# A change to a kernel

A Trainium2 kernel in Tile. Each change is traced through the code before it is run; then its result is given, and at the end why.

## The inputs

From the reference program:

~~~python
D_MODEL = 1024
BATCH = 1
SEQ = 512
DEPTH = 2
DEC_BATCH = 1
DEC_SEQ = 32
PAST_LEN = 512
CHUNK = 64
D_CONV = 1024
CONV_W = 3
N_HEADS = 16
QK_NOPE = 64
QK_ROPE = 32
V_HEAD = 64
Q_LORA = 384
KV_LORA = 256
D_FF = 2816
ROPE_THETA = 10000.0
EPS = 1e-6
Q_BLOCK = 128
ATTN_SCALE = (QK_NOPE + QK_ROPE) ** -0.5
NEG_INF = -1e30
D_IN = 3 * D_CONV + Q_LORA + KV_LORA + QK_ROPE + 2 * D_MODEL
kernel_name = "hybrid_shortconv_mla_stream_step"
_drawn_inputs = setup_inputs
def setup_inputs(seed: int = 0) -> dict:
    key = jax.random.key(seed)
    ks = jax.random.split(key, 24)
    f32 = jnp.float32
    def nrm(k, shape, scale):
        return jax.random.normal(k, shape, f32) * scale
    def gain(k, n):
        return 1.0 + 0.05 * jax.random.normal(k, (DEPTH, n), f32)
    return {
        "x_prompt": nrm(ks[0], (BATCH, SEQ, D_MODEL), 1.0),
        "x_sample": nrm(ks[1], (DEC_BATCH, DEC_SEQ, D_MODEL), 1.0),
        "state_conv": nrm(ks[2], (DEPTH, DEC_BATCH, CONV_W - 1, D_CONV), 1.0),
        "cache_ckv": nrm(ks[3], (DEPTH, DEC_BATCH, PAST_LEN, KV_LORA), 1.0),
        "cache_krope": nrm(ks[4], (DEPTH, DEC_BATCH, PAST_LEN, QK_ROPE), 1.0),
        "w_in": nrm(ks[5], (DEPTH, D_MODEL, D_IN), D_MODEL ** -0.5),
        "norm_attn_pre": gain(ks[6], D_MODEL),
        "norm_attn_post": gain(ks[7], D_MODEL),
        "norm_q": gain(ks[8], Q_LORA),
        "norm_kv": gain(ks[9], KV_LORA),
        "w_uq": nrm(ks[10], (DEPTH, Q_LORA, N_HEADS * (QK_NOPE + QK_ROPE)), Q_LORA ** -0.5),
        "w_ukv": nrm(ks[11], (DEPTH, KV_LORA, N_HEADS * (QK_NOPE + V_HEAD)), KV_LORA ** -0.5),
        "conv_w": nrm(ks[12], (DEPTH, CONV_W, D_CONV), CONV_W ** -0.5),
        "w_conv_out": nrm(ks[13], (DEPTH, D_CONV, D_MODEL), D_CONV ** -0.5),
        "w_attn_out": nrm(ks[14], (DEPTH, N_HEADS * V_HEAD, D_MODEL), (N_HEADS * V_HEAD) ** -0.5),
        "w_merge": nrm(ks[15], (DEPTH, D_MODEL, D_MODEL), D_MODEL ** -0.5),
        "norm_ffn_pre": gain(ks[16], D_MODEL),
        "norm_ffn_post": gain(ks[17], D_MODEL),
        "w_gate_up": nrm(ks[18], (DEPTH, D_MODEL, 2 * D_FF), D_MODEL ** -0.5),
        "w_down": nrm(ks[19], (DEPTH, D_FF, D_MODEL), D_FF ** -0.5),
    }
def setup_inputs(seed=0):
    import zlib
    import numpy as np
    out = dict(_drawn_inputs(seed))
    spreads = {}
    factors = {'norm_q': 7.212}
    for name, (base, spread) in spreads.items():
        noise = np.random.default_rng([zlib.crc32(name.encode()), seed]).standard_normal(out[name].shape)
        drawn = base * np.exp(spread * noise) if base else spread * noise
        out[name] = __import__('jax').numpy.asarray(drawn.astype(out[name].dtype))
    for name, factor in factors.items():
        out[name] = (out[name] * factor).astype(out[name].dtype)
    return out
~~~

## The kernel

This version passes the check below. Parts that the changes do not touch are left out, as marked.

~~~python
from contextlib import ExitStack
import concourse.bass as bass
import concourse.tile as tile
from concourse import mybir
from concourse._compat import with_exitstack
F32 = mybir.dt.float32
F32R = mybir.dt.float32r
I32 = mybir.dt.int32
AF = mybir.ActivationFunctionType
ALU = mybir.AluOpType
AX = mybir.AxisListType
P = 128
NL = 2
T = 544
TH = 272
NP = 512
NS = 32
PB = NP - TH
NC = 8
FFC = 22
EPS = 1e-6
QSCALE2 = 96.0
GO = {"attn_pre": 0, "attn_post": 8, "ffn_pre": 16, "ffn_post": 24, "q": 32, "kv": 35, "conv": 37}
NG = 61
VEC = {mybir.EngineType.DVE, mybir.EngineType.Activation}
TB3 = (0, 128, 144)
SHUF = [(i + 16) % 32 for i in range(32)]
# ... lines 28 to 52 left out
):
    nc = tc.nc
    pe, dve, act, pool = nc.tensor, nc.vector, nc.scalar, nc.gpsimd
    const = ctx.enter_context(tc.tile_pool(name="const", bufs=1))
    rawp = ctx.enter_context(tc.tile_pool(name="rawp", bufs=1))
    wp = ctx.enter_context(tc.tile_pool(name="wp", bufs=1))
    bp = ctx.enter_context(tc.tile_pool(name="bp", bufs=17))
    tp = ctx.enter_context(tc.tile_pool(name="tp", bufs=6))
    sp = ctx.enter_context(tc.tile_pool(name="sp", bufs=6))
    psp = ctx.enter_context(tc.tile_pool(name="psp", bufs=1, space=bass.MemoryType.PSUM))
    dramp = ctx.enter_context(tc.tile_pool(name="dramp", bufs=1, space=bass.MemoryType.DRAM))
    uid = [0]
    def nm(s):
        uid[0] += 1
        return f"{s}_{uid[0]}"
    def blk(shape, dt=F32, s="b"):
        return bp.tile(shape, dt, tag="b", name=nm(s))
    def tmp(shape, dt=F32, s="t"):
        return tp.tile(shape, dt, tag="t", name=nm(s))
    def small(shape, dt=F32, s="s"):
        return sp.tile(shape, dt, tag="s", name=nm(s))
    def tiny(shape, s="y"):
        return sp.tile(shape, F32, tag="y", name=nm(s), bufs=16)
    wide = [False]
    turn = [0]
    cnt = {}
    def ring(key, n):
        cnt[key] = cnt.get(key, -1) + 1
        return f"{key}{cnt[key] % n}"
    def bank(tag):
        t = ring(tag, {"d": 3, "s": 2, "t": 2, "v": 1}[tag])
        return psp.tile([P, 512], F32, tag=t, name=nm("ps_" + t))
    def psd(n=512):
        tag = "d"
        if wide[0]:
            tag = "dstdstd"[turn[0] % 7]
            turn[0] += 1
        return bank(tag)[:, :n]
    def f32(ap):
        return ap.bitcast(F32)
    ident = const.tile([P, P], F32, name="ident")
    ones = const.tile([P, P], F32, name="ones")
    cosT = const.tile([P, T], F32, name="cosT")
    sinT = const.tile([P, T], F32, name="sinT")
    gn = const.tile([P, NL, NG], F32, name="gn")
    histt = const.tile([P, NL, NC, 2], F32, name="histt")
    nc.scalar.dma_start(gn, gains)
    dve.memset(ones, 1.0)
    act.activation(tiny([P, 1]), ones[:, 0:1], AF.Square)
    x_mid = [dramp.tile([2, P, NC, TH], F32, name=f"x_mid{l}") for l in range(NL)]
    x_end = dramp.tile([2, P, NC, TH], F32, name="x_end")
    def g(l, key, c):
        return gn[:, l, GO[key] + c : GO[key] + c + 1]
    def split(hi, lo, src, eng_hi=None):
        act.copy(hi, src)
        dve.tensor_sub(lo, src, f32(hi))
    def raw_tile(spare=False):
        return blk([P, 1024], F32, "raw") if spare else rawp.tile([P, 1024], F32, tag=ring("raw", 2), name=nm("raw"))
    def w_tile(big):
        return blk([P, 2, 1024], F32R, "w") if big else wp.tile([P, 2, 1024], F32R, tag=ring("w", 3), name=nm("w"))
    def prep(src, width, big=False, spare=False):
        raw, w = raw_tile(spare), w_tile(big)
        nc.sync.dma_start(raw[:, :width], src)
        split(w[:, 0, :width], w[:, 1, :width], raw[:, :width])
        return w
    pre = {}
    def fetch(key, *args):
        if key not in pre:
            pre[key] = prep(*args)
    def take(key, *args):
        return pre.pop(key) if key in pre else prep(*args)
    feed, loaded, free, now = [], [], [0], [0]
    def load_next():
        key, src, width, gate = feed.pop(0)
        raw = raw_tile()
        nc.sync.dma_start(raw[:, :width], src)
        loaded.append((key, raw, width, gate, now[0]))
    def split_next():
        key, raw, width, gate, _ = loaded.pop(0)
        w = w_tile(gate is not None)
        split(w[:, 0, :width], w[:, 1, :width], raw[:, :width])
        pre[key] = w
        if gate is None:
            free[0] -= 1
    def tick():
        now[0] += 1
        if loaded and loaded[0][4] <= now[0] - 2 and (loaded[0][3]() if loaded[0][3] is not None else free[0] > 0):
            split_next()
        if feed and len(loaded) < 2:
            load_next()
    def claim(key):
        while key not in pre:
            if not loaded:
                load_next()
            split_next()
        return pre.pop(key)
    def mm3(ps, whi, wlo, xhi, xlo, first, last):
        pe.matmul(ps, lhsT=wlo, rhs=xhi, start=first, stop=False)
        pe.matmul(ps, lhsT=whi, rhs=xlo, start=False, stop=False)
        pe.matmul(ps, lhsT=whi, rhs=xhi, start=False, stop=last)
    def dense(ps, w, rhs, nk, off=0, k0=0, first=True, last=True):
        for k in range(nk):
            o = off + k * P
            mm3(ps, w[:, 0, o : o + P], w[:, 1, o : o + P], rhs[0][:, k0 + k, :], rhs[1][:, k0 + k, :],
                first and k == 0, last and k == nk - 1)
            if chains and (k % 4 == 3 or k == nk - 1):
                step()
    chains = []
    def step():
        with tc.high_priority(offset=100):
            for ch in list(chains):
                if next(ch, 0) == 0:
                    chains.remove(ch)
    def drain():
        while chains:
            step()
    class Acc:
        def __init__(self):
            self.t = None
            self.q = []
        def square(self, src):
            sq = small([P, TH], s="sq")
            act.activation(sq, src, AF.Square)
            self.q.append(sq)
        def merge(self):
            sq = self.q.pop(0)
            if self.t is None:
                self.t = sq
            else:
                n = small([P, TH], s="acc")
                dve.tensor_add(n, self.t, sq)
                self.t = n
        def add(self, src):
            self.square(src)
            self.merge()
    def rsqrt_cols(accs):
        n = 3 * len(accs)
        ps = psd(n)
        v = tiny([P, 12], "v")[:, :n]
        for i, (acc, scale, eps) in enumerate(accs):
            for b, o in enumerate(TB3):
                pe.matmul(ps[:, 3 * i + b : 3 * i + b + 1], lhsT=acc.t[:, o : o + P], rhs=ones[:, 0:1], start=True, stop=True)
        for i, (acc, scale, eps) in enumerate(accs):
            dve.tensor_scalar(v[:, 3 * i : 3 * i + 3], ps[:, 3 * i : 3 * i + 3], scale, eps, op0=ALU.mult, op1=ALU.add)
# ... lines 197 to 206 left out
        dve.scalar_tensor_tensor(y, t, 0.5625, y, op0=ALU.add, op1=ALU.mult)
        return [y[:, 3 * i : 3 * i + 3] for i in range(len(accs))]
    def bcast(y, tag="v"):
        ps = bank(tag)[:, :TH]
        for b, o in enumerate(TB3):
            pe.transpose(ps[:, o : o + P], y[:, b : b + 1].to_broadcast([P, P]), ident)
        return ps
    FS = 1.0 / (NC * P)
    def stages(n, *fs):
        for t in range(n + len(fs) - 1):
            for d, f in enumerate(fs):
                if 0 <= t - d < n:
                    f(t - d)
    NW = NC // 2
    def pair(t, c):
        return t[:, 2 * c : 2 * c + 2, :]
    def wide_r(r):
        return r.unsqueeze(1).to_broadcast([P, 2, TH])
    class Acc2:
        def __init__(self):
            self.q = []
            self.w = None
            self.t = None
        def square(self, src):
            sq = tmp([P, 2, TH], s="sqw")
            act.activation(sq, src, AF.Square)
            self.q.append(sq)
        def merge(self):
            sq = self.q.pop(0)
            if self.w is None:
                self.w = sq
            else:
                dve.tensor_add(self.w, self.w, sq)
        def fold(self):
            self.t = small([P, TH], s="acc")
            dve.tensor_add(self.t, self.w[:, 0, :], self.w[:, 1, :])
    def norm_split(l, key, src, r):
        hi = blk([P, NC, TH], F32R, "hh")
        lo = blk([P, NC, TH], F32R, "hl")
        t = {}
        def scale(c):
            t[c] = tmp([P, 2, TH], s="hf")
            dve.tensor_mul(t[c], pair(src, c), wide_r(r))
            for e in range(2):
                act.mul(hi[:, 2 * c + e, :], t[c][:, e, :], g(l, key, 2 * c + e))
        def low(c):
            for e in range(2):
                cc = 2 * c + e
                dve.scalar_tensor_tensor(lo[:, cc, :], t[c][:, e, :], g(l, key, cc), f32(hi[:, cc, :]),
                                         op0=ALU.mult, op1=ALU.subtract)
        stages(NW, scale, low)
        return hi, lo
    def post_chain(pre_l, pre_key, m, acc, xb, x_dst, gaps, hf, full=None, raw=None, scales=None, keep=None):
        def pause(i):
            for _ in range(gaps[i]):
                yield
# ... lines 263 to 266 left out
        acc2 = Acc2()
        if raw is not None:
            hi = blk([P, NC, TH], F32R, "gh")
            lo = blk([P, NC, TH], F32R, "gl")
        def scale(c):
            dve.tensor_mul(pair(m, c), pair(m, c), wide_r(r))
        def resid(c):
            dve.tensor_add(pair(xb, c), pair(m, c), pair(xb, c))
            (nc.scalar if pre_key is None else nc.gpsimd).dma_start(pair(x_dst, c), pair(xb, c))
            if pre_key is None:
                return
            if raw is not None:
                for k in (2 * c, 2 * c + 1):
                    act.mul(hi[:, k, :], xb[:, k, :], g(pre_l, pre_key, k))
            else:
                acc2.square(pair(xb, c))
        def low(c):
            for k in (2 * c, 2 * c + 1):
                dve.scalar_tensor_tensor(lo[:, k, :], xb[:, k, :], g(pre_l, pre_key, k), f32(hi[:, k, :]),
                                         op0=ALU.mult, op1=ALU.subtract)
            acc2.square(pair(xb, c))
        if pre_key is None:
            stages(NW, scale, resid)
            return
        fs = (scale, resid) + (() if raw is None else (low,)) + (lambda c: acc2.merge(),)
        for t in range(NW + len(fs) - 1):
            for i, f in enumerate(fs):
                if 0 <= t - i < NW:
                    f(t - i)
            yield from pause(4)
        acc2.fold()
        if raw is not None:
            raw[hf] = hi, lo
        yield from pause(2)
        d = rsqrt_cols([(acc2, FS, EPS)])[0]
        yield from pause(3)
        r = bcast(d)
        if raw is not None:
            if keep is not None:
                keep[hf] = xb
            t, r = r, scales[0][:, hf, :]
            act.copy(r, t)
            scales[1].add(hf)
            yield from pause(5)
        if full is not None:
            full[hf] = norm_split(pre_l, pre_key, xb, r)
    class P1Src:
        def __init__(self, a, b):
            self.s = a, b
        def __contains__(self, hf):
            return hf in self.s[hf]
        def __getitem__(self, hf):
            return self.s[hf][hf]
    def first_chain(hf, raw, rr, full):
        xb = blk([P, NC, TH], F32, "x0")
        hi = blk([P, NC, TH], F32R, "gh")
        lo = blk([P, NC, TH], F32R, "gl")
        raw[hf] = hi, lo
        acc = Acc2()
        def load(q):
            nc.sync.dma_start(pair(xb, q), pair(x0[hf], q))
        def scale(q):
            for c in (2 * q, 2 * q + 1):
                act.mul(hi[:, c, :], xb[:, c, :], g(0, "attn_pre", c))
                dve.scalar_tensor_tensor(lo[:, c, :], xb[:, c, :], g(0, "attn_pre", c), f32(hi[:, c, :]),
                                         op0=ALU.mult, op1=ALU.subtract)
# ... lines 333 to 346 left out
    def rope_apply(xr):
        sh = tmp([P, T], s="sh")
        dve.stream_shuffle(sh, xr, SHUF)
        dve.tensor_mul(sh, sh, sinT)
        dve.tensor_mul(xr, xr, cosT)
        dve.tensor_add(xr, xr, sh)
    h, raws = {}, {}
    wide[0] = True
    rr = tmp([P, 2, TH], s="rr")
    (load_a, scale_a, norm_a), (load_b, scale_b, norm_b) = [first_chain(hf, raws, rr, h) for hf in range(2)]
    with tc.manual_schedule(engines=VEC):
        raw, w = raw_tile(True), w_tile(False)
        for q in range(NW):
            s = slice(256 * q, 256 * q + 256)
            load_a(q)
            nc.sync.dma_start(raw[:, s], w_in[0, 0, :, s])
            scale_a(q)
            split(w[:, 0, s], w[:, 1, s], raw[:, s])
        pre[("in", 0, 0)] = w
        fetch(("in", 0, 1), w_in[0, 1], 1024, False, True)
        next(norm_a)
        fetch(("in", 0, 2), w_in[0, 2], 1024)
        for q in range(NW):
            load_b(q)
    nc.sync.dma_start(ident, ident_d)
    nc.sync.dma_start(histt, hist)
    H = (0, 2, 3, 4, 6, 9, 10, 12, 14)
    F = (3, 3, 0, 2, 0)
    GM = ((1, 3, 8, 9, 0, 0), (7, 2, 10, 6, 0, 0))
    GD = ((1, 3, 5, 3, 0, 0), (2, 3, 7, 4, 1, 4))
    for l in range(NL):
        wide[0] = True
        def win_tiles(ms, run=1, src=None):
            src = h if src is None else src
            ms = list(ms)
            for a in range(0, len(ms), run):
                ws = {}
                for hf in range(2):
                    for m in ms[a : a + run]:
                        if m not in ws:
                            ws[m] = claim(("in", l, m)) if run > 1 and l > 0 else take(("in", l, m), w_in[l, m], 1024)
                        while hf not in src:
                            step()
                        ps = psd(TH)
                        dense(ps, ws[m], src[hf], NC)
                        yield m, hf, ps
        def gate_u(ue, cs, hf, ps):
            if hf == 0:
                dve.tensor_mul(ue[:, 2 : 2 + TH], cs[0], ps)
            else:
                dve.tensor_mul(ue[:, 2 + TH : 2 + NP], cs[1][:, :PB], ps[:, :PB])
                dve.tensor_mul(ue[:, NP + 4 :], cs[1][:, PB:], ps[:, PB:])
# ... lines 399 to 401 left out
        acck = [Acc(), Acc()]
        first = [{}, {}]
        ue0 = tmp([P, NP + NS + 4], s="ue")
        def p1_evict(m, hf, ps):
            scaled = l == 0 or hf == 1
            if m == 6:
                first[0][hf] = small([P, TH], s="cs")
                if scaled:
                    dve.tensor_mul(first[0][hf], ps, rr[:, hf, :])
                    dve.tensor_mul(first[0][hf], first[0][hf], rr[:, hf, :])
                else:
                    act.copy(first[0][hf], ps)
            elif m == 7:
                gate_u(ue0, first[0], hf, ps)
            else:
                dst = lat[hf][:, m, :] if m < 5 else kr[:, hf * TH : (hf + 1) * TH]
# ... lines 418 to 424 left out
        def qk_norms(hf):
            qk[hf], qk[2 + hf] = rsqrt_cols([(acck[hf], 1.0 / 256, EPS), (accq[hf], QSCALE2 / 384, EPS * QSCALE2)])
        if l == 0:
            pend = []
            def evict(n):
                for _ in range(n):
                    p1_evict(*pend.pop(0))
            after = {
                (0, 0): lambda: w3(3),
# ... lines 434 to 447 left out
            def w3(m):
                if m == 5:
                    nc.sync.dma_start(cosT, rope[0])
                    nc.sync.dma_start(sinT, rope[1])
                fetch(("in", 0, m), w_in[0, m], 1024, True, m in (4, 5))
            with tc.manual_schedule(engines=VEC):
                for m, hf, ps in win_tiles(range(8), 8, raws):
                    pend.append((m, hf, ps))
                    if (m, hf) in after:
                        after[(m, hf)]()
        else:
            pend = []
            for m, hf, ps in win_tiles(range(8), 8, P1Src(h, raws)):
                pend.append((m, hf, ps))
                if hf == 0 or hf in sready:
                    while pend:
                        p1_evict(*pend.pop(0))
                tick()
                if (m, hf) == (2, 1):
                    qk_norms(0)
                if (m, hf) == (6, 1):
                    qk_norms(1)
            while 1 not in h:
                step()
            while loaded:
                split_next()
            vec.__exit__(None, None, None)
        wide[0] = False
        slot = [blk([P, 4, NP], F32R, f"slot{i}") for i in range(2)]
        mrow = (96, 32)
# ... lines 478 to 483 left out
        qsn = const.tile([P, 8, 64], F32, tag="qsn", name=nm("qsn"))
        pool.memset(qsn, 0.0)
        z = [blk([P, NC, TH], F32, "z") for _ in range(2)]
        ncv = const.tile([P, NC, 4], F32, name=f"ncv{l}")
        def conv_units():
            for i in range(NC):
# ... lines 490 to 504 left out
                L = NP + NS + 2
# ... lines 506 to 519 left out
        def gate_units():
            for hf in range(2):
                tg[hf] = blk([P, NC, TH], F32, "tg")
            for m in range(NC):
                wg = prep(w_in[l, 30 + m], 1024)
                for hf in range(2):
                    ps = psd(TH)
                    dense(ps, wg, h[hf], NC)
                    act.copy(tg[hf][:, m, :], ps)
                    yield
        def chain_units():
            yield from conv_units()
            yield from gate_units()
        du = chain_units()
        def fill(n=1):
            for _ in range(n):
                next(du, None)
# ... lines 537 to 540 left out
        for hf in range(2):
# ... lines 542 to 546 left out
        for hf in range(2):
            r = bcast(qk[2 + hf], "t")
            q_ = blk([P, 2, 3, TH], F32R, "qn")
            for k in range(3):
                t = small([P, TH], s="qf")
                dve.scalar_tensor_tensor(t, lat[hf][:, k, :], g(l, "q", k), r, op0=ALU.mult, op1=ALU.mult)
                split(q_[:, 0, k, :], q_[:, 1, k, :], t)
            qn.append((q_[:, 0], q_[:, 1]))
        nc.gpsimd.dma_start(ckv_out[l], cf)
        rope_apply(kr)
# ... lines 557 to 562 left out
        cns = const.tile([NS, 2, 256], F32R, tag="cns", name=nm("cns"))
# ... lines 564 to 574 left out
        TB = {(0, 1): (0, 0), (0, 0): (0, 256), (1, 0): (1, 0), (1, 1): (1, 256), (1, 2): (2, 256), (1, 3): (2, 0)}
        vs = {}
        def attn_group(r):
            wa = prep(w_a[l, r, :, 0:384], 384)
            xr = tmp([P, T], s="xr")
            for hf in range(2):
                ps = psd(TH)
                dense(ps, wa, qn[hf], 3)
                act.copy(xr[:, hf * TH : (hf + 1) * TH], ps)
            rope_apply(xr)
            split(rh, rl, xr[:, :NP])
            for i in range(4):
                s = slice(32 * i, 32 * i + 32)
                split(qbd[s, 0, r, s], qbd[s, 1, r, s], xr[s, NP:])
# ... lines 589 to 618 left out
        def prep_q(j):
            for hf in range(2):
                ps = psd(TH)
                dense(ps, wbs[j], qn[hf], 3)
                n = TH if hf == 0 else PB
                for i in range(2):
                    s = slice(64 * i, 64 * i + 64)
                    split(slot[i][s, 0, hf * TH : hf * TH + n], slot[i][s, 1, hf * TH : hf * TH + n], ps[s, :n])
                    if hf == 1:
                        act.copy(qsn[s, j, 32 * i : 32 * i + 32], ps[s, PB:])
        probs = {}
        last_exp = [None]
        def attn_s(k, qt):
# ... lines 632 to 635 left out
            q = slice(qt * P, qt * P + P)
            mm3(ps[:, :n], sl[:, 0, q], sl[:, 1, q], sl[:, 2, :n], sl[:, 3, :n], True, True)
            mx = tiny([P, 1])
            dve.tensor_reduce(mx, ps[:, :nk], axis=AX.X, op=ALU.max, negate=True)
            pr = tmp([P, NP], s="pr")
            sm = tiny([P, 1])
# ... lines 642 to 646 left out
        TP = (((1, 1, 1), (2, 0, 0), (3, 1, 0)),
              ((0, 2, 0), (1, 3, 0), (2, 2, 1), (3, 3, 1)),
              ((1, 3, 3), (2, 2, 2), (3, 3, 2)))
        def attn_t(b):
            pt = bank("t")
            for o, qt, kt in TP[b]:
                pe.transpose(pt[:, o * P : o * P + P], probs[qt][:, kt * P : kt * P + P], ident)
            o = 0 if b == 1 else P
            split(pth[:, b, o:], ptl[:, b, o:], pt[:, o:])
        def attn_pv(k):
# ... lines 657 to 660 left out
            for qp in range(2):
                nkt = 2 + 2 * qp
                for kt in range(nkt):
                    b, o = TB[(qp, kt)]
                    both = v[:, kt, a : a + 2, :]
                    out = pv[:, qp * 256 : qp * 256 + 256]
                    pe.matmul(out, lhsT=both, rhs=ptl[:, b, o : o + 256], start=kt == 0, stop=False)
                    pe.matmul(out, lhsT=both, rhs=pth[:, b, o : o + 256], start=False, stop=kt == nkt - 1)
            s, low = slice(64 * i, 64 * i + 64), slice(64 - 64 * i, P - 64 * i)
            rest = tmp([P, NP], s="rest")
# ... lines 671 to 680 left out
        for k in range(16):
# ... lines 682 to 690 left out
            attn_t(0)
            if k % 4 == 0 and k > 0:
                attn_v(k // 4)
            if k % 2 == 1 and k < 15:
                prep_k(k // 2 + 1)
            if k % 4 == 2 and k < 14:
                attn_group(k // 4 + 1)
            fill()
            attn_t(1)
            attn_t(2)
            if k % 2 == 1 and k < 15:
                prep_q(k // 2 + 1)
            if k in H:
# ... lines 704 to 708 left out
        for src, dst in ((ckv_t, ct[:, :, :, :NP]), (ckv_n, cn)):
            raw = rawp.tile([P, 1024], F32, tag=ring("raw", 2), name=nm("raw"))
            nc.sync.dma_start(raw, src[l])
            rr = raw.rearrange("p (a b) -> p a b", a=2 if src is ckv_t else 4)
            split(dst[:, 0], dst[:, 1], rr)
        act.copy(ct[:, :, :, NP:], f32(c[:, :, :, NP:]))
        qcs, prs, ptss = {}, {}, {}
        def smp_q(hh):
            uk = rawp.tile([P, 4, 256], F32, tag=ring("raw", 2), name=nm("uk"))
            nc.sync.dma_start(uk, w_ukt[l, hh])
            qc = blk([P, 2, 2, 256], F32R, "qc")
            for m in range(2):
                ps = psd(256)
                for j in range(4):
                    pe.matmul(ps[:, j * 64 : j * 64 + 64], lhsT=uk[:, j, m * P : m * P + P],
                              rhs=qsn[:, 4 * hh + j, :], start=True, stop=True)
                split(qc[:, 0, m, :], qc[:, 1, m, :], ps)
            qcs[hh] = qc
        def smp_s(hh, gi):
# ... lines 728 to 731 left out
            for n0 in (0, TH):
                ps = bank("s")[:, :TH]
                ns = slice(n0, n0 + TH)
                for k in range(2):
                    mm3(ps, qc[:, 0, k, gg], qc[:, 1, k, gg], ct[:, 0, k, ns], ct[:, 1, k, ns], k == 0, False)
                mm3(ps, qbd[:, 0, 2 * hh + gi], qbd[:, 1, 2 * hh + gi], krs[:, 0, ns], krs[:, 1, ns], False, True)
                mx = tiny([P, 1])
                dve.tensor_reduce(mx, ps, axis=AX.X, op=ALU.max, negate=True)
                mxs.append(mx)
                pss.append(ps)
            mx = tiny([P, 1])
            dve.tensor_tensor(mx, mxs[0], mxs[1], op=ALU.min)
            for i, n0 in enumerate((0, TH)):
                sm = tiny([P, 1])
                last_exp[0] = act.activation(pr[:, n0 : n0 + TH], pss[i], AF.Exp, bias=mx, accum_out=sm)
                sms.append(sm)
            sm = tiny([P, 1])
            dve.tensor_add(sm, sms[0], sms[1])
# ... lines 750 to 768 left out
        def smp_c(hh):
            pts, pte = ptss[hh]
            cx = tmp([P, 2, 256], s="cx")
            for m in range(2):
                ps = psd(256)
                mo = slice(m * P, m * P + P)
                for kt in range(4):
                    mm3(ps, cn[:, 0, kt, mo], cn[:, 1, kt, mo], pts[:, 0, kt, :], pts[:, 1, kt, :], kt == 0, False)
                mm3(ps, cns[:, 0, mo], cns[:, 1, mo], pte[:, 0, :], pte[:, 1, :], False, True)
                act.copy(cx[:, m, :], ps)
            cxs[hh] = cx
        def smp_v(hh):
            uv = rawp.tile([P, 2, 512], F32, tag=ring("raw", 2), name=nm("uv"))
            nc.sync.dma_start(uv, w_uv[l, hh])
            ps = psd(256)
            for j in range(4):
                for m in range(2):
                    pe.matmul(ps[:, j * 64 : j * 64 + 64], lhsT=uv[:, m, j * P : j * P + P],
                              rhs=cxs[hh][:, m, j * 64 : j * 64 + 64], start=m == 0, stop=m == 1)
            p4 = ps.rearrange("p (j i q) -> p j i q", j=4, i=2)
            for i in range(2):
                s = slice(64 * i, 64 * i + 64)
                act.copy(at[1][s, 4 * hh : 4 * hh + 4, PB:], p4[s, :, i, :])
        def expand(src, dst):
            for hf in range(2):
                hi = blk([P, NC, TH], F32R, "xh")
                lo = blk([P, NC, TH], F32R, "xl")
                for q in range(4):
                    s = slice(2 * q, 2 * q + 2)
                    split(hi[:, s, :], lo[:, s, :], src[hf][:, s, :])
                dst.append((hi, lo))
        zz, aa = [], []
        smp_q(0)
# ... lines 802 to 821 left out
        smp_v(1)
        expand(z, zz)
        fill(100)
        expand(at, aa)
        wide[0] = True
        with tc.issue_after(last_exp[0].ins):
            for hf in range(2):
                for q in range(4):
                    s = slice(2 * q, 2 * q + 2)
                    act.activation(tg[hf][:, s, :], tg[hf][:, s, :], AF.Sigmoid)
        for m in range(NC):
            wo = prep(w_mix[l, m], 1024)
            for hf in range(2):
                ps = psd(TH)
                dense(ps, wo, zz[hf], NC)
                dve.tensor_mul(tg[hf][:, m, :], tg[hf][:, m, :], ps)
        mxb = [(blk([P, NC, TH], F32R, "mh"), blk([P, NC, TH], F32R, "ml")) for _ in range(2)]
        for m in range(NC):
            wg = prep(w_in[l, 38 + m], 1024)
            sg = [None, None]
            for hf in range(2):
                ps = psd(TH)
                dense(ps, wg, h[hf], NC)
                sg[hf] = small([P, TH], s="sg")
                act.activation(sg[hf], ps, AF.Sigmoid)
            wo = prep(w_mix[l, 8 + m], 1024)
            for hf in range(2):
                ps = psd(TH)
                dense(ps, wo, aa[hf], NC)
                dve.tensor_mul(sg[hf], sg[hf], ps)
                dve.tensor_add(sg[hf], sg[hf], tg[hf][:, m, :])
                split(mxb[hf][0][:, m, :], mxb[hf][1][:, m, :], sg[hf])
        def tail(units, key, widths, rhs, l, post_key, pre_l, pre_key, x_src, x_dst, gaps, outs, before=None):
            mres = [blk([P, NC, TH], F32, "m") for _ in range(2)]
            accs = [Acc(), Acc()]
            ws = {}
            left = [NC, NC]
            for n, (m, hf) in enumerate(units):
                left[hf] -= 1
                ps = psd(TH)
                if before is not None:
                    before(m, hf)
                for pi, wdt in enumerate(widths):
                    if (m, pi) not in ws:
                        ws[(m, pi)] = claim((key, m, pi))
                    dense(ps, ws[(m, pi)], rhs(hf, pi), wdt // P, first=pi == 0, last=pi == len(widths) - 1)
                    if (m, 1 - hf) not in units[n + 1 :] or (m, hf) == (5, 0) and len(widths) > 1:
                        del ws[(m, pi)]
                        if key == "mg" and m < 3 or key == "dn" and m != 6:
                            free[0] += 1
                    if pi < len(widths) - 1:
                        tick()
                done.add((key, m, hf))
                if accs[hf].q:
                    accs[hf].merge()
                accs[hf].square(ps)
                act.mul(mres[hf][:, m, :], ps, g(l, post_key, m))
                if left[hf] == 0:
                    accs[hf].merge()
                if (key, m, hf) == ("mg", 0, 1):
                    act.activation(tiny([P, 1]), ones[:, 0:1], AF.Silu)
                tick()
                if left[hf] == 0:
                    xb = blk([P, NC, TH], F32, "xb")
                    for q in range(NW):
                        nc.gpsimd.dma_start(pair(xb, q), pair(x_src(hf), q))
                    chains.append(post_chain(pre_l, pre_key, mres[hf], accs[hf], xb, x_dst(hf), gaps[hf], hf, **outs[hf]))
        done = set()
        last = l == NL - 1
        GR, GN = 4, 6
        DW = (1024, 1024, 768)
        def after(*u):
            return lambda: u in done
        def w_g(j, gate):
            return ("gu", j), w_gu[l, j], 1024, gate
        def w_d(m, gate):
            return [(("dn", m, p), w_dn[l, m, :, 1024 * p : 1024 * p + DW[p]], DW[p], gate) for p in range(3)]
        feed += [(("mg", m, 0), w_mix[l, 16 + m], 1024, None if m < 3 else lambda: True) for m in range(8)]
        feed += [w_g(j, None) for j in range(3)] + [w_g(j, after("mg", j, 1)) for j in range(3, 2 * GR)]
        feed += [w_g(j, None) for j in range(2 * GR, 2 * GN)]
        xs = x0 if l == 0 else x_end
        r2 = tmp([P, 2, TH], s="r2")
        vec = tc.manual_schedule(engines=VEC)
        vec.__enter__()
        free[0] = 3
        load_next()
        for _ in range(3):
            load_next()
            split_next()
        load_next()
        now[0] += 1
        units = [(m, hf) for hf in range(2) for m in range(8)]
        h2, ready, keep = {}, set(), {}
        tail(units, "mg", (1024,), lambda hf, pi: mxb[hf], l, "attn_post", l, "ffn_pre",
                  lambda hf: xs[hf], lambda hf: x_mid[l][hf], GM,
                  [dict(raw=h2, scales=(r2, ready), keep=keep)] * 2)
        fx = [blk([P, 4, 2, TH], F32, "fx") for _ in range((FFC + 3) // 4)]
        wg, held, sls = {}, [], {}
        def gate(i, hf, ps):
            sl = small([P, TH], s="sl")
            dve.tensor_mul(sl, ps, r2[:, hf, :])
            act.activation(sl, sl, AF.Silu)
            sls[(i, hf)] = sl
        def up(i, hf, ps):
            sl = sls[(i, hf)]
            dve.tensor_mul(sl, sl, r2[:, hf, :])
            dve.tensor_mul(fx[i // 4][:, i % 4, hf, :], sl, ps)
        xf = {}
        later = []
        def form(name, k, src):
            if name not in xf:
                xf[name] = blk([P, 2, 4, TH], F32R, "xf")
            hi, lo = xf[name][:, 0, k : k + 2, :], xf[name][:, 1, k : k + 2, :]
            act.copy(hi, src)
            while later:
                later.pop(0)()
            later.append(lambda: dve.tensor_sub(lo, src, f32(hi)))
        def x_forms():
            def quarter(hf, half, k):
                return keep[hf][:, 4 * half + k : 4 * half + k + 2, :]
            for hf in range(2):
                while hf not in ready:
                    yield False
                for half in range(2):
                    for k in (0, 2):
                        q = quarter(hf, half, k)
                        for e in range(2):
                            c = 4 * half + k + e
                            dve.scalar_tensor_tensor(q[:, e, :], q[:, e, :], g(l, "ffn_pre", c), r2[:, hf, :],
                                                     op0=ALU.mult, op1=ALU.mult)
                        if hf == 0 or half == 1:
                            form(("B11", "B21", "", "B22")[2 * hf + half], k, q)
                        yield True
            b11, b21, b12, b22 = [lambda k, hf=hf, half=half: quarter(hf, half, k) for hf in range(2) for half in range(2)]
            for name, o, x, y, op in (("T1", b11, b11, b12, ALU.subtract), ("T3", b12, b22, b12, ALU.subtract),
                                      ("T2", b22, b22, b11, ALU.add), ("T4", b21, b22, b21, ALU.subtract)):
                for k in (0, 2):
                    dve.tensor_tensor(o(k), x(k), y(k), op=op)
                    form(name, k, o(k))
                    yield True
            while later:
                later.pop(0)()
        NB = FFC - GN
        wt, rws = {}, {}
        wlater = []
        def w_load(b):
            def src(u, half):
                return w_gu[l, 2 * (GN + b) + u, :, 512 * half : 512 * half + 512]
            ra = blk([P, 2048], F32, "ra")
            g0, s3, s2, s1 = [ra[:, o : o + 512] for o in range(0, 2048, 512)]
            nc.sync.dma_start(s1, src(1, 0))
            nc.sync.dma_start(s3, src(1, 0))
            nc.sync.dma_start(s2, src(0, 0))
            nc.sync.dma_start(g0, src(0, 0))
            nc.gpsimd.dma_start(s1, src(1, 1), accum_op=ALU.add)
            nc.gpsimd.dma_start(s3, src(0, 0), accum_op=ALU.add)
            nc.gpsimd.dma_start(s2, s1, accum_op=ALU.add)
            rb = rawp.tile([P, 1024], F32, tag=ring("raw", 2), name=nm("raw"))
            nc.sync.dma_start(rb[:, 0:512], src(0, 1))
            u1 = tmp([P, 512], s="u1")
            nc.sync.dma_start(u1, src(1, 1))
            rws[b] = ra, rb, u1
        def produce(n):
# ... lines 985 to 991 left out
            wd = 512 if j == 3 else 1024
            w = wt[n] = w_tile(n % 5 < 2 or b == NB - 1)
            act.copy(w[:, 0, :wd], src)
            while wlater:
                wlater.pop(0)()
            wlater.append(lambda: dve.tensor_sub(w[:, 1, :wd], src, f32(w[:, 0, :wd])))
            if n == 4 * NB - 1:
                wlater.pop(0)()
            if j == 2 and b + 2 < NB:
                w_load(b + 2)
        runs = [(i, hf) for hf in range(2) for i in range(GR)] + [(i, hf) for i in range(GR, GN) for hf in range(2)]
        xg = x_forms()
        xdone, xq = [False], [0]
        for n, (i, hf) in enumerate(runs):
            while hf not in h2:
                step()
            pss = []
            for u in range(2):
                if (i, u) not in wg:
                    wg[(i, u)] = claim(("gu", 2 * i + u))
                ps = psd(TH)
                normed = i >= GR and hf == 0
                if normed:
                    for half in range(2):
                        q = xf[("B11", "B21")[half]]
                        dense(ps, wg[(i, u)], (q[:, 0], q[:, 1]), 4, off=512 * half, first=half == 0, last=half == 1)
                else:
                    dense(ps, wg[(i, u)], h2[hf], NC)
                if hf == 1 and not 3 <= 2 * i + u < 2 * GR:
                    free[0] += 1
                pss.append(ps)
                if normed:
                    if u == 0:
                        sls[(i, hf)] = sl = small([P, TH], s="sl")
                        act.activation(sl, ps, AF.Silu)
                    else:
                        dve.tensor_mul(fx[i // 4][:, i % 4, hf, :], sls[(i, hf)], ps)
                elif hf in ready:
                    while held:
                        a = held.pop(0)
                        gate(a[0], a[1], a[2][0])
                        up(a[0], a[1], a[2][1])
                    if u == 0:
                        gate(i, hf, ps)
                    else:
                        if (i, hf) not in sls:
                            gate(i, hf, pss[0])
                        up(i, hf, ps)
                tick()
                d = 2 * n + u - 4 * GR
                if n >= GR - 1:
                    for _ in range(2 if d < 0 else 1):
                        if next(xg, None) is None:
                            break
                if d == 1:
# ... lines 1047 to 1049 left out
                if d in (4, 6):
                    produce(xq[0])
                    xq[0] += 1
            if (i, hf) not in sls:
                held.append((i, hf, pss))
        for _ in xg:
            pass
        while chains:
            step()
        for m in (0, 1, 2, 3, 4, 5, 6, 7, 5):
            feed += w_d(m, None if m != 6 else after("dn", 3, 0))
        if not last:
            feed += [(("in", l + 1, m), w_in[l + 1, m], 1024, after("dn", 7, 0) if m < 8 else None) for m in range(10)]
        ff = [[(blk([P, n, TH], F32R, "fh"), blk([P, n, TH], F32R, "fl")) for n in (8, 8, 6)] for _ in range(2)]
        def f_split(hf, gi, k):
            s = slice(k, k + 2)
            split(ff[hf][gi][0][:, s, :], ff[hf][gi][1][:, s, :], fx[2 * gi + k // 4][:, k % 4 : k % 4 + 2, hf, :])
        todo = [(hf, gi, k) for hf in range(2) for gi, n in enumerate((8, 8, 6)) for k in range(0, n, 2)]
        order = ("B11", "T3", "T2", "T1", "B21", "B22", "T4")
        for b in range(NB):
# ... lines 1070 to 1072 left out
            for f in range(7):
# ... lines 1074 to 1080 left out
                if f == 0:
                    act.copy(sl[:, 0, :], ps)
                elif f == 2:
                    dve.tensor_sub(sl[:, 1, :], sl[:, 0, :], ps)
                    dve.tensor_add(up2[:, 0, :], sl[:, 1, :], banks[1])
                elif f == 3:
                    dve.tensor_add(up2[:, 1, :], up2[:, 0, :], ps)
                    dve.tensor_add(sl[:, 1, :], sl[:, 1, :], ps)
                elif f == 4:
                    dve.tensor_add(sl[:, 0, :], sl[:, 0, :], ps)
                elif f == 5:
                    dve.tensor_add(sl[:, 1, :], sl[:, 1, :], ps)
                    act.activation(sl, sl, AF.Silu)
                elif f == 6:
                    dve.tensor_add(up2[:, 0, :], up2[:, 0, :], ps)
                    dve.scalar_tensor_tensor(fx[i // 4][:, i % 4, :, :], up2, -1.0, sl, op0=ALU.mult, op1=ALU.mult)
                while b == 0 and f < 2 and xq[0] < 3 + f:
                    produce(xq[0])
                    xq[0] += 1
                if f in (1, 3, 5, 6):
                    produce(n + 4)
                e = f if b == NB - 1 else -1
                if b == NB - 2 and f in (4, 6) or e == 2:
                    load_next()
                if e in (0, 5):
                    split_next()
                if e in (1, 2, 3, 4):
                    f_split(*todo.pop(0))
        free[0] = 0
        def f_splits(m, hf):
            if (m, hf) == (0, 0):
                for _ in range(4):
                    f_split(*todo.pop(0))
                split_next()
                for _ in range(9):
                    f_split(*todo.pop(0))
            while todo and (m, hf) == (0, 1):
                f_split(*todo.pop(0))
        units = [(m, hf) for m in range(5) for hf in range(2)] + [(5, 0), (6, 0), (7, 0), (7, 1), (6, 1), (5, 1)]
        h, raws, sready = {}, {}, set()
        outs = [{}, {}]
        if not last:
            rr = tmp([P, 2, TH], s="rr")
            outs = [dict(full=h), dict(full=h, raw=raws, scales=(rr, sready))]
        tail(units, "dn", DW, lambda hf, pi: ff[hf][pi], l, "ffn_post", l + 1, None if last else "attn_pre",
             lambda hf: x_mid[l][hf], lambda hf: y_out[hf] if last else x_end[hf], GD, outs, f_splits)
        if last:
            drain()
            vec.__exit__(None, None, None)
def _layout(inputs):
    import numpy as np
    d = {k: np.asarray(v) for k, v in inputs.items()}
    def tiles(w, mt):
        k, n = w.shape
        return np.ascontiguousarray(w.reshape(k // P, P, n // mt, mt).transpose(2, 1, 0, 3)).reshape(n // mt, P, -1)
    def halves(x):
        return np.ascontiguousarray(x.reshape(2, TH, NC, P).transpose(0, 3, 2, 1))
    a = {}
    a["x0"] = halves(np.concatenate([d["x_prompt"][0], d["x_sample"][0]], axis=0))
    a["hist"] = np.ascontiguousarray(d["state_conv"][:, 0].reshape(NL, 2, NC, P).transpose(3, 0, 2, 1))
    gl = []
    for k in ("norm_attn_pre", "norm_attn_post", "norm_ffn_pre", "norm_ffn_post", "norm_q", "norm_kv"):
        gl.append(d[k].reshape(NL, -1, P).transpose(2, 0, 1))
    gl.append(d["conv_w"].reshape(NL, 3, NC, P).transpose(3, 0, 2, 1).reshape(P, NL, 24))
    a["gains"] = np.ascontiguousarray(np.concatenate(gl, axis=2))
    pos = np.arange(T, dtype=np.float32)
# ... lines 1147 to 1149 left out
    a["rope"] = np.stack([np.tile(np.concatenate([cos, cos]), (4, 1)), np.tile(np.concatenate([-sin, sin]), (4, 1))]).astype(np.float32)
# ... lines 1151 to 1160 left out
    a["krope_t"] = np.ascontiguousarray(np.tile(d["cache_krope"][:, 0].transpose(0, 2, 1), (1, 4, 1)))
    win, wa, wb, wmix, wgu, wdn, wukt, wuv = ([] for _ in range(8))
    for l in range(NL):
        w = d["w_in"][l]
        cols = [w[:, 3072:3712], np.tile(w[:, 3712:3744], (1, 4))]
        for i in range(NC):
            cols += [w[:, o + i * P : o + i * P + P] for o in (1024, 2048, 0)]
        cols += [w[:, 3744:4768], w[:, 4768:5792]]
        win.append(tiles(np.concatenate(cols, axis=1), P))
        uq = d["w_uq"][l].reshape(384, 16, 96)
        ukv = d["w_ukv"][l].reshape(256, 16, 128)
# ... lines 1172 to 1174 left out
        vv = np.ascontiguousarray(ukv[:, :, 64:]).reshape(256, 1024)
        wa.append(np.concatenate([qr, tiles(vv, 256)], axis=2))
        wb.append(np.concatenate([qnp, tiles(kn.reshape(256, 1024), P)], axis=2))
        wmix.append(np.concatenate([tiles(d[k][l], P) for k in ("w_conv_out", "w_attn_out", "w_merge")], axis=0))
        gu = tiles(d["w_gate_up"][l], P)
        wgu.append(np.stack([gu[:FFC], gu[FFC:]], axis=1).reshape(2 * FFC, P, 1024))
        wdn.append(tiles(d["w_down"][l], P))
        wukt.append(kn.reshape(256, 2, 4, P).transpose(1, 3, 2, 0).reshape(2, P, 4, 256))
        wuv.append(vv.reshape(2, P, 2, 512).transpose(2, 1, 0, 3))
    for k, v in (("w_in", win), ("w_a", wa), ("w_b", wb), ("w_mix", wmix), ("w_gu", wgu), ("w_dn", wdn), ("w_ukt", wukt), ("w_uv", wuv)):
        a[k] = np.ascontiguousarray(np.stack(v))
    return a
_OUTS = [("y_out", (2, P, NC, TH)), ("conv_out", (NL, P, NC, 4)), ("ckv_out", (NL, P, 2, T)), ("kr_out", (NL, 32, T))]
def kernel(**inputs):
    import numpy as np
    import concourse.bacc as bacc
    from concourse.bass_utils import run_bass_kernel_spmd
    nc = bacc.Bacc("TRN2", target_bir_lowering=False, num_devices=1)
    a = _layout(inputs)
    arrays, args = {}, []
    for name, v in a.items():
        arrays[f"in_{name}"] = v
        args.append(nc.dram_tensor(f"in_{name}", v.shape, F32, kind="ExternalInput").ap())
    for name, shape in _OUTS:
        args.append(nc.dram_tensor(f"out_{name}", shape, F32, kind="ExternalOutput").ap())
    with tile.TileContext(nc, schedule_with_timeline_sim=True) as tc, tc.manual_schedule(engines={mybir.EngineType.SP, mybir.EngineType.Pool, mybir.EngineType.PE}):
        kernel_body(tc, *args)
    r = run_bass_kernel_spmd(nc, [arrays], core_ids=[0]).results[0]
# ... lines 1203 to 1206 left out
    def o(v):
        return np.ascontiguousarray(v)
# ... lines 1209 to 1211 left out
~~~

## The check

Each version is built for the chip and then run in the instruction-level simulator with its race detector on. The run must end, and the outputs must be finite and agree with the reference within bounds. A version can fail by a data race, a semaphore race, a deadlock, NaN or inf, wrong values, a read of memory that it has not written, or a refusal by the build. The simulator fills memory that was never written with NaN and refuses most reads of bytes that still belong to an earlier tile. Tile gives a tile its slot at its first write; tiles of one tag take their slots in the order in which the code first writes them, while other ready work may be reordered; a deadlock over slots is found when the kernel is built. The race detector takes semaphore waits and drains, with what follows from them, as order. Queue order serves between TensorE's matmuls and transposes, except in the row-tile case below; on another engine it does not order a compute instruction's write after an earlier compute instruction's read, whatever the distance. It also counts as data races, when nothing orders them, two engines on one PSUM bank and 32-partition quadrant, reads included; two matmuls from different row tiles of one tiling mode into one bank and quadrant; and two Pool instructions in which different Q7 cores both read or both write the same 16 partitions, the cores being counted from each operand's start partition. A wait on an engine's compute instruction covers its earlier compute instructions. Most reads of SBUF or PSUM bytes last written under another tensor's name are refused, padding included.

## Change 1, to the kernel above

~~~diff
--- before.py
+++ after.py
@@ -122,14 +122,22 @@
     def take(key, *args):
         return pre.pop(key) if key in pre else prep(*args)
     feed, loaded, free, now = [], [], [0], [0]
+    def direct():
+        return bool(feed) and feed[0][0][0] == "in" and feed[0][3] is not None
     def load_next():
+        w = w_tile(True) if direct() else None
         key, src, width, gate = feed.pop(0)
-        raw = raw_tile()
-        nc.sync.dma_start(raw[:, :width], src)
-        loaded.append((key, raw, width, gate, now[0]))
+        if w is None:
+            raw = raw_tile()
+            nc.sync.dma_start(raw[:, :width], src)
+        else:
+            nc.sync.dma_start(w[:, 1, :width], src.bitcast(F32R))
+            raw = f32(w[:, 1, :])
+        loaded.append((key, raw, width, gate, now[0], w))
     def split_next():
-        key, raw, width, gate, _ = loaded.pop(0)
-        w = w_tile(gate is not None)
+        key, raw, width, gate, _, w = loaded.pop(0)
+        if w is None:
+            w = w_tile(gate is not None)
         split(w[:, 0, :width], w[:, 1, :width], raw[:, :width])
         pre[key] = w
         if gate is None:
@@ -138,7 +146,11 @@
         now[0] += 1
         if loaded and loaded[0][4] <= now[0] - 2 and (loaded[0][3]() if loaded[0][3] is not None else free[0] > 0):
             split_next()
-        if feed and len(loaded) < 2:
+        if direct():
+            for _ in range(2):
+                if direct() and feed[0][3]():
+                    load_next()
+        elif feed and len(loaded) < 2:
             load_next()
     def claim(key):
         while key not in pre:
@@ -864,7 +876,12 @@
                 for pi, wdt in enumerate(widths):
                     if (m, pi) not in ws:
                         ws[(m, pi)] = claim((key, m, pi))
-                    dense(ps, ws[(m, pi)], rhs(hf, pi), wdt // P, first=pi == 0, last=pi == len(widths) - 1)
+                    half = wdt // P // 2 if key == "dn" and hf == 1 and m > 4 else 0
+                    if half:
+                        dense(ps, ws[(m, pi)], rhs(hf, pi), half, first=pi == 0, last=False)
+                        tick()
+                    dense(ps, ws[(m, pi)], rhs(hf, pi), wdt // P - half, off=half * P, k0=half,
+                          first=pi == 0 and not half, last=pi == len(widths) - 1)
                     if (m, 1 - hf) not in units[n + 1 :] or (m, hf) == (5, 0) and len(widths) > 1:
                         del ws[(m, pi)]
                         if key == "mg" and m < 3 or key == "dn" and m != 6:
~~~

### Trace

1. The diff, hunk by hunk.
 - `direct()` is new. It is true when the head of `feed` has a key starting with "in" and a gate that is not None.
 - `load_next` now takes `w_tile(True)` (tag "b", pool `bp`, 17 slots, shape [P, 2, 1024], F32R) for such an entry. It sends the weights with `nc.sync.dma_start` into `w[:, 1, :width]`, and `raw` becomes the F32 view of that same half. Otherwise it uses a raw tile as before. The `loaded` tuple grows to six items.
 - `split_next` unpacks six items and allocates `w` only if it is None.
 - `tick` may load up to two direct entries per call, with no limit of two on `loaded`. Other entries keep the old condition.
 - `tail` cuts each dense of "dn", hf 1, m > 4 into two halves with an extra `tick()` between them. It touches the PSUM tile `ps`, the weight column offsets and the rhs index `k0`.

2. Which entries become direct? `feed += [(("in", l + 1, m), w_in[l + 1, m], 1024, after("dn", 7, 0) if m < 8 else None) for m in range(10)]` is executed when `not last`, so only for l = 0. Entries m = 0..7 have a gate and are direct; 8 and 9 go through raw tiles. The "mg", "gu" and "dn" keys never match "in". The path is therefore executed eight times, during or after the layer 0 down-projection.

3. Tuple shape. The `loaded.append` has six items and the unpack has six. `loaded[0][3]` and `loaded[0][4]` in `tick` are still the gate and the time. This closes.

4. The halved dense. For wdt = 1024, `half` is 4. The first call uses k = 0..3, columns 0..511, rhs 0..3, start on k = 0. The second uses `off=half * P` = 512, `k0=half` = 4, with 8 - 4 = 4 passes covering columns 512..1023 and rhs 4..7. For wdt = 768, `half` is 3: columns 0..383 with rhs 0..2, then columns 384..767 with rhs 3..5.
 `first` is `pi == 0 and not half`, which is false on every second half, so the bank is not restarted there. With `half` = 0, `wdt // P - half` is the full count and `off` is 0, the old call. `last` is given only to the second half of the last piece. The products and their order are unchanged. The step count also stays at two per piece: k = 3 in each half of a 1024 piece, k = 2 in each half of the 768 piece. This closes.

5. Can the added tick delete or steal something still in use? It may call `split_next`, which adds to `pre`; `ws` was already claimed. `free[0]` is raised only after the second half, after the last matmul on the tile has been traced. So the `wp` ring cannot be reused before its last reader. This closes.

6. Timing of direct loads. At the start of unit (7, 1), the repeated tiles ("dn", 5, p) wait for `free`: two are in `loaded` and one is in `feed`.
 - The tick after piece 1 splits dn5.0 and loads dn5.2.
 - The middle tick of piece 2 finds an "in" entry at the head with its gate met, and loads in0 and in1.
 - The closing tick splits dn5.1 and loads in2 and in3.
 - The middle tick of piece 0 of (6, 1) loads in4 and in5. The tick after that piece loads in6 and in7.
 Every dn load precedes the in loads on the SP queue, so no remaining dn weight sits behind a direct load.

7. Do eight "b" slots deadlock? Live in (6, 1) are `ff` of half 1 (6), one `mres`, one `xb` and the three dn 6 tiles, once chain 0 has released its `mres`. That is 11, leaving 6 of 17. Splits run at most one per tick: in0 to in3 in (5, 1), the rest later, by when the pieces of dn 6 have been released. The eight tiles thus fit. The `norm_split` pair of chain 0 then takes the third dn 6 slot and one that the (5, 1) matmuls on `ff[1][0]` release. Those matmuls use weights already split. Part of `post_chain` is left out, so its exact step numbers are not fixed. On the printed lines no cycle is found, though the margin is thin.

8. In-place split. `act.copy(w[:, 0], raw)` reads the second half. `dve.tensor_sub(w[:, 1], raw, f32(w[:, 0]))` then reads and overwrites that half element for element. The overwrite needs the ACT read to be finished; the DVE instruction also reads `w[:, 0]`, which that ACT instruction writes, so its wait covers the read. Source and destination coincide exactly, so there is no shifted overlap. `raw[:, :width]` lies in bytes written by the DMA under the same tile name. No race and no unwritten read follow.

9. Is the DMA operand legal? The line is `nc.sync.dma_start(w[:, 1, :width], src.bitcast(F32R))`. `w` comes from `blk([P, 2, 1024], F32R, "w")`, so the destination is float32r. The source is declared F32 in DRAM and is bitcast to F32R. The question is whether equal labels on both sides make this a plain copy.
 The Trainium skill, in "DMA: Bandwidth & Descriptors", answers it. A float32r source is read as float32, so a DMA whose destination is float32r always counts as a cast; the source bitcast changes nothing. Casting in a DMA belongs to SWDGE alone, issued from GpSimd, and this limit is enforced at build time.
 The issuing engine here is `nc.sync`, which is HWDGE. The operand pair therefore falls on the forbidden side.

10. Do other printed loads already use this form? Each printed `nc.sync.dma_start` that fills SBUF has an F32 destination, among them `raw`, `uk`, `uv`, `cosT`, `u1`, pieces of `ra`. F32R data is made from them afterwards by compute instructions such as those of `split`. So the new line is the first printed HWDGE DMA with a float32r destination, and nothing printed contradicts step 9.

11. Is the line reached? By step 2 it is traced eight times in layer 0, with Python-level conditions only. By step 6 the first is in unit (7, 1). Even with other tick counts, `claim(("in", 1, m))` in layer 1 would call `load_next` and take the direct branch. The instruction is built on every path.

12. Weighing. The halved accumulation, the tuple, the in-place split and the order of the loads close. The slot budget is tight, but any deadlock there would appear only when the traced program is scheduled. The HWDGE DMA into a float32r tile is certain on every schedule and is met earlier, while the instruction is built. The forecast is a refusal by the build at that `dma_start`.

Verdict before the run: the build refuses it (chance of passing: 10 in 100).

### Result

The version was refused by the build.

~~~text
ValueError: only gpsimd can initiate dmas that cast (dtypes that differ, or float32r to float32r), but attempted to cast in_=AP(tensor=DRamTensorHandle(name='in_w_in', shape=VecI64([2, 46, 128, 1024]), dtype=dt.float32r, base_partition=0, manual_sbuf_range=None, manual_base_name=None, donated_from=None), offset=6029312, ap=[[1024, 128], [1, 1024]], const_val=None, runtime_checks=(), dep_tracking_offset=None) to out=AP(tensor=Tile(name='w_1519_11381', shape=VecI64([128, 2, 1024]), dtype=dt.float32r, base_partition=0, manual_sbuf_range=None, manual_base_name=None, donated_from=None), offset=1024, ap=[[2048, 128], [1, 1024]], const_val=None, runtime_checks=(), dep_tracking_offset=None)
  line 1142, in kernel_body: tail(units, "dn", DW, lambda hf, pi: ff[hf][pi], l, "ffn_post", l + 1, None if last else "attn_pre",
  line 882, in tail: tick()
  line 152, in tick: load_next()
  line 134, in load_next: nc.sync.dma_start(w[:, 1, :width], src.bitcast(F32R))
~~~

## Trying a fix

Step 9 found this fault: `nc.sync` may not start the float32r-to-float32r transfer from `in_w_in` to `w_1519_11381`, whose offset 1024 is `w[:, 1, :]`. The repair needs F32 on both sides; moving the DMA to gpsimd would disturb the planned SP order.

~~~diff
--- before.py
+++ after.py
@@ -132,5 +132,5 @@
             nc.sync.dma_start(raw[:, :width], src)
         else:
-            nc.sync.dma_start(w[:, 1, :width], src.bitcast(F32R))
+            nc.sync.dma_start(f32(w[:, 1, :width]), src)
             raw = f32(w[:, 1, :])
         loaded.append((key, raw, width, gate, now[0], w))
~~~

Source and destination are now both F32, so the DMA is a plain byte copy, which `nc.sync` may start. `split` still reads F32 and writes both halves as float32r before any matmul. The build now reaches scheduling for the first time. Eight direct tiles beside `ff`, `mres`, `xb` and `norm_split` reach 18 against 17 slots, one of which waits for the (5, 1) matmuls on `ff[1][0]`. That wait appears acyclic, but left-out lines leave a deadlock risk. Chance of passing: 77 in 100.

The patched version was refused by the build.

~~~text
DOES NOT COMPILE: [INTERNAL_ERROR] [NCC_INLA001] Unhandled exception with message: === BIR verification failed ===
Reason: Instruction output is consumed by FP32r matmult I-11628 but is not rounded to FP32r
Instruction: I-11382
Opcode: DMACopy
Instruction Source: (DMACopy: I-11382)Source Kernel "kernel:"File "kernel.py",line 134
Output index: 0
Argument AP:
Access Pattern: [[2048,128],[1,1024]]
Offset: 1024
Memory Location: {w_1519_11381}@SB<0,103168>(128x8192)#Internal DebugInfo: <w_1519_11381||[128, 2, 1024]>
[cut]
~~~

### A second try, on top of the first

The first try's cause held, but its patch fell short: the F32 labels let line 134 be traced, and a second rule refuses them. DMACopy I-11382 writes `w_1519_11381` at offset 1024, the half `w[:, 1, :]`, unrounded, and FP32r matmult I-11628 consumes that location. That `split` overwrites the half first does not satisfy the verifier. Line 134, the change's in-place staging, is therefore at fault under either label. The message is cut. The weights need an F32 tile of their own and a `w` written only by `split`. `raw_tile(True)` gives one from tag "b", which keeps the early loads off the two-slot ring. Each split then briefly holds two "b" slots, so `tick` must bound `loaded`. No other printed DMA fills a float32r tile.

~~~diff
--- before.py
+++ after.py
@@ -126,17 +126,11 @@
         return bool(feed) and feed[0][0][0] == "in" and feed[0][3] is not None
     def load_next():
-        w = w_tile(True) if direct() else None
+        raw = raw_tile(direct())
         key, src, width, gate = feed.pop(0)
-        if w is None:
-            raw = raw_tile()
-            nc.sync.dma_start(raw[:, :width], src)
-        else:
-            nc.sync.dma_start(f32(w[:, 1, :width]), src)
-            raw = f32(w[:, 1, :])
-        loaded.append((key, raw, width, gate, now[0], w))
+        nc.sync.dma_start(raw[:, :width], src)
+        loaded.append((key, raw, width, gate, now[0]))
     def split_next():
-        key, raw, width, gate, _, w = loaded.pop(0)
-        if w is None:
-            w = w_tile(gate is not None)
+        key, raw, width, gate, _ = loaded.pop(0)
+        w = w_tile(gate is not None)
         split(w[:, 0, :width], w[:, 1, :width], raw[:, :width])
         pre[key] = w
@@ -149,5 +143,5 @@
         if direct():
             for _ in range(2):
-                if direct() and feed[0][3]():
+                if direct() and len(loaded) < 3 and feed[0][3]():
                     load_next()
         elif feed and len(loaded) < 2:
~~~

Only `split` writes the float32r tiles, so both refusals go. With at most three loads outstanding, (6, 1) starts with 6 "b" slots free for the direct entries and gains one per dn 6 piece. In (5, 1), `norm_split` and the splits of direct entries also take "b" slots; should they wait for matmuls on `ff[1][0]`, those need neither. `post_chain` is partly left out, so a slot deadlock is the main risk. Chance of passing: 72 in 100.

The patched version passed the check.

The pass confirms that separate F32 raw tiles clear both refusals, and that the program builds and computes right values; the patched version was not run on a chip. It cures the fault for the check, giving up the in-place landing and loads beyond three outstanding. The cap was not tested alone. The slot counts rest partly on the left-out lines of `post_chain`. The second try's "Only `split` writes the float32r tiles" holds for the tiles of `load_next` and `split_next`: `produce`, `form` and `norm_split` also write float32r tiles, by compute instructions.

## Why change 1 failed

Two rules decide the case. By the first message, and by the Trainium skill's "DMA: Bandwidth & Descriptors", a DMA with a float32r destination casts, a float32r source included, and only gpsimd may start it; `nc.sync` is HWDGE. The second rule, from the back end's verifier, was hidden behind the first: a matmul that reads float32r may not consume a location that a plain F32 DMA like this one wrote without rounding, even though in this code a rounded write replaces those bytes before the matmul reads them.

Before the change neither rule was touched, because `load_next` filled an F32 `raw` tile by DMA and in `split_next` only `split` wrote `w`, through `act.copy` and `dve.tensor_sub` with float32r outputs.

On a chip. The build refuses this version, so no program exists and nothing reaches a chip.

The trace in hindsight. The forecast was right, and by the real cause. Steps 9 and 11 decided it. Step 8 is right that the in-place `split` has no race, but its "No race and no unwritten read follow" did not cover the verifier's rounding rule, which the first try then met.

Step 7 is false in its timing: the direct DMA is the tile's first write and is issued before its split, so the slots are asked for earlier than its count by splits says. The feared slot deadlock did not appear: the version of the first try, with the same eight in-place tiles, got as far as the back end's verifier with an address for `w_1519_11381`. The patched version, with its own slot pattern, passed.

To carry over. When a change points an `nc.sync` DMA of an `ExternalInput` straight at a tile that float32r matmuls read, expect a refusal under either label: a float32r destination counts as a cast, which only gpsimd may start, and an F32 view of the same tile leaves an unrounded write in it. The way that passed here is to land the data in an F32 tile of its own and let compute instructions write the float32r tile; a casting DMA from gpsimd was not tried.
